# A change to a kernel

A Trainium2 kernel in raw Bass. Each change is traced through the code before it is run; then its result is given, and at the end why.

## The inputs

From the reference program:

~~~python
D_MODEL = 1024
BATCH = 1
SEQ = 512
DEPTH = 1
N_META = 16
D_MIX = 2 * D_MODEL
D_SSD = D_MIX // 2
SSD_HEAD_DIM = 64
SSD_HEADS = D_SSD // SSD_HEAD_DIM
SSD_GROUPS = 2
SSD_HEADS_PER_GROUP = SSD_HEADS // SSD_GROUPS
SSD_STATE = 128
SSD_CONV = 4
SSD_CHUNK = 256
D_XBC = D_SSD + 2 * SSD_GROUPS * SSD_STATE
D_S5 = D_MIX - D_SSD
S5_GROUP_WIDTH = 16
S5_GROUPS = D_S5 // S5_GROUP_WIDTH
S5_STATE = 64
D_FF = 4 * D_MODEL
D_IN_PROJ = D_SSD + D_XBC + SSD_HEADS + D_S5
NORM_EPS = 1e-5
DT_MIN = 0.001
DT_MAX = 0.1
_first_inputs = first_inputs
_narrow_inputs = first_inputs
DEPTH_2 = 2
CTX_LEN = 256
GRID_W = 64
CONV_DIM = 512
CONV_K = 31
NA_HEADS = 8
HEAD_DIM = 64
NA_DIM = NA_HEADS * HEAD_DIM
NA_KH_MAX = 8
NA_KW = 16
ROPE_THETA = 10000.0
FFN_DIM = 2816
FFN_CONV_K = 3
N_BRANCH = 2
EPS = 1e-6
GLU_END = 2 * CONV_DIM
QKV_END = GLU_END + 3 * NA_DIM
IN_DIM = QKV_END + N_BRANCH * D_MODEL
_drawn_inputs = setup_inputs
def setup_inputs(seed=0):
    out = dict(first_inputs(seed))
    for name, value in second_inputs(seed + 1).items():
        if name != "x":
            out[name + "_2"] = value
    return out
def setup_inputs(seed=0):
    import zlib
    import numpy as np
    out = dict(_drawn_inputs(seed))
    spreads = {}
    factors = {'lam_re': 6.675,
     'ctx_2': 2.748,
     'norm1_g_2': 8.0,
     'conv_dw_b_2': 8.0,
     'conv_ln_g_2': 8.0,
     'conv_ln_b_2': 8.0,
     'na_rpb_2': 8.0,
     'norm2_g_2': 6.392,
     'ffn_dw_b_2': 6.896,
     'final_norm_g_2': 2.837}
    for name, (base, spread) in spreads.items():
        noise = np.random.default_rng([zlib.crc32(name.encode()), seed]).standard_normal(out[name].shape)
        drawn = base * np.exp(spread * noise) if base else spread * noise
        out[name] = jnp.asarray(drawn.astype(out[name].dtype))
    for name, factor in factors.items():
        out[name] = (out[name] * factor).astype(out[name].dtype)
    return out
~~~

## The kernel

This version passes the check below. Parts that the changes do not touch are left out, as marked.

~~~python
import math
import numpy as np
import concourse.bass as bass
import concourse.mybir as mybir
from concourse.alu_op_type import AluOpType as ALU
F32 = mybir.dt.float32
F32R = mybir.dt.float32r
ACT = mybir.ActivationFunctionType
AX = mybir.AxisListType
P = 128
DM = 1024
NT = DM // P
SEQ, N_META = 512, 16
# ... lines 14 to 27 left out
CONV, KTAP = 512, 31
PADT = KTAP // 2
# ... lines 30 to 36 left out
R = 4
CREDIT = 4
U_U, U_DT, U_XBC, U_Z = 0, 8, 9, 21
U_OUT1, U_GLU, U_OUT2, U_FF = 29, 37, 53, 61
N_B1 = U_FF + 4 * 16
N_ADA = 2 * 48
U_ADA = U_GLU + R
N_LAYER = 20 + 24 + 8 + 16 + 8 + 16 + 8 + 12 + 8
N_UNITS = N_B1 + 3 * N_LAYER + 8
# ... lines 46 to 48 left out
def vec_layout():
    at = 0
    for name, n in ([("g_mix", 8), ("cw0", 12), ("cw1", 12), ("cw2", 12), ("cw3", 12), ("cb", 12),
                     ("dtb", 1), ("alog", 1), ("dskip", 8), ("g_ssd", 8), ("b_glu", 16), ("g_s5", 8),
                     ("g_mlp", 8), ("g_final", 8), ("gf2", 8), ("c", 16), ("eps5", 1), ("eps6", 1), ("halfpi", 1), ("one", 1)]
                    + [(f"{n}{l}", k) for l in range(2) for n, k in
                       (("bada", 48), ("n1", 8), ("n2", 8), ("dw", 4 * KTAP), ("dwb", 4), ("lng", 4), ("lnb", 4),
# ... lines 56 to 62 left out
class Steps:
    def __init__(self, sem, names, first=0):
        self.sem, self.names, self.n = sem, names, len(names)
        self.first, self.taken = first, 0
    def part(self, passes):
        s = Steps(self.sem, self.names, self.taken)
        self.taken += passes
# ... lines 70 to 72 left out
    def past(self, step, i=0, back=0):
        return (i + (self.first + CREDIT - back)) * self.n + self.names.index(step) + 1
def build(nc, A, out):
    base, K = 16640, 1024
    def at(name, shape, offset, dt=F32):
        assert base + offset + int(np.prod(shape[1:])) * 4 <= 229368, name
        return nc.alloc_sbuf_tensor_at(name, shape, dt, offset=base + offset, align_bytes=4)
# ... lines 80 to 87 left out
    whi = at("whi", [P, R, 8, P], 16 * K, F32R)
    wlo = at("wlo", [P, R, 8, P], 32 * K, F32R)
    O_H, O_HC, O_X = 48 * K, 64 * K, 72 * K
    res = at("res", [P, NT, SEQ], O_H)
    resc = at("resc", [P, NT, CTX], O_HC)
    XB = NT * TM * 4
    xhi = at("xhi", [P, NT, TM], O_X, F32R)
    xlo = at("xlo", [P, NT, TM], O_X + XB, F32R)
    O_HH = O_X + 2 * XB
    O_HL = O_HH + 16 * K
    hhi = at("hhi", [P, NT, SEQ], O_HH, F32R)
    hlo = at("hlo", [P, NT, SEQ], O_HL, F32R)
    O_C = O_HL + 16 * K
# ... lines 101 to 107 left out
    O_KC = O_M + 832 + 256
    kctx = at("kctx", [P, 4, CTX], O_KC)
    vctx = at("vctx", [P, 2, CONV], O_KC + 4 * K)
    SC = O_KC + 8 * K
    ps = nc.alloc_psum_tensor("ps", [P, 8, 512], F32)
# ... lines 113 to 120 left out
    def col(name, k=0):
        return vec[:, bass.ds(VEC[name][0] + k, 1)]
    def colr(name, n, k=0):
        return vec[:, VEC[name][0] + k:VEC[name][0] + k + n]
# ... lines 125 to 128 left out
    acc_free = [sem(f"acc_free{s}") for s in range(R)]
# ... lines 130 to 136 left out
    def loop(eng, n, body):
        if n == 1:
            body(0)
        else:
            with eng.Fori(0, n) as i:
                body(i)
# ... lines 143 to 146 left out
    def split_hi(act, g, i=0, rb=0):
        if g >= N_UNITS:
# ... lines 149 to 153 left out
    def split_lo(pool, g, i=0, rb=0):
        if g >= N_UNITS:
# ... lines 156 to 159 left out
    def pool_units(pool, U, n, per=4):
        def body(i):
            for j in range(per):
                split_lo(pool, U + j + R, i, per // R)
        loop(pool, n, body)
    def act_units(act, U, n, per=4):
# ... lines 166 to 168 left out
        loop(act, min(n, (N_UNITS - R - U) // per), body)
    def pe_unit(pe, g, i, rb, xh, xl, T, nk=8, ready=None, dual=False, wide=False, c0=0):
        s, rnd = slot(g, i, rb)
        pe.wait_ge(lo_done[s], raw_round(g if g < U_GLU else g + R, i, rb) + (1 if g < U_GLU else 0))
        pe.wait_ge(acc_free[s], rnd + 1)
        parts = [(s, 0, T)] if not wide else [(2 * s, 0, T)] if T <= 512 else [(2 * s, 0, HALF), (2 * s + 1, HALF, TM)]
        last = None
        for kt in range(nk):
            if ready is not None:
# ... lines 178 to 188 left out
    def read_out(g, i=0, rb=0, back=0):
        return slot(g, i, rb)[1] + 2 - back
    def all_freed(eng, U):
        for s in range(R):
            eng.wait_ge(acc_free[s], (U - 1 - s) // R + 2 if U > s else 1)
    NS = SC + 32 * K
# ... lines 195 to 202 left out
    def norm_act(act, n, src, T, eps, ready=None, split=True, shift=None, dst=None):
        for kt in range(NT):
            if ready is not None:
# ... lines 206 to 211 left out
        act.activation(flat(o, T), ps[:, 6:8, 0:HALF] if T > 512 else ps[:, 7, 0:T], ACT.Sqrt,
                                  bias=col(eps)).then_inc(n_root.sem, 1)
        if split:
            for kt in range(NT):
                act.wait_ge(n_t.sem, n_t.past("t", hi_before[n] + kt))
                b = shift(kt) if shift else 0.0
                act.activation((dst or (xhi, xlo))[0][:, kt, 0:T], ntt[:, kt % 2, 0:T], ACT.Identity, bias=b).then_inc(n_hi.sem, 1)
# ... lines 219 to 226 left out
    def norm_dve(dve, n, src, T, gain, split=True, shift=None, dst=None):
# ... lines 228 to 237 left out
        dve.reciprocal(r, r)
# ... lines 239 to 268 left out
    xin = at("xin", [P, NT, TM], O_HH)
    cin = at("cin", [P, 2, 3 + TM + 1], O_HH)
    cac = at("cac", [P, 2, TM], O_HH + 8 * (TM + 4))
    zs = at("zs", [P, NT, SEQ], O_HL)
    uT = at("uT", [P, NT, TM], SC)
    xbc = at("xbc", [P, XBC_TILES, NCH * CHUNK], SC + 4 * NT * TM)
# ... lines 275 to 281 left out
    s_conv = steps("conv", "conv")
# ... lines 283 to 295 left out
    def proj_act(act):
        def u_body(i):
            for j in range(4):
                s, rnd = slot(U_U + j, i, 1)
                act.wait_ge(unit_done[s], rnd + 2)
                act.activation(flat(uT[:, i * 4 + j], TM), acc(s, TM), ACT.Copy).then_inc(acc_free[s], 1)
# ... lines 302 to 305 left out
        act.activation(flat(dtx[:, :], TM), ps[0:16, 2 * s:2 * s + 2, 0:HALF], ACT.Identity, bias=col("dtb")[0:16]).then_inc(acc_free[s], 1)
        act.activation(sp1[:, 0:1], col("alog")[0:16], ACT.Exp).then_inc(s_dta.sem, 1)
        split_hi(act, U_DT + R)
        act.wait_ge(s_dtd.sem, s_dtd.past("absneg"))
        act.activation(dty[:, :], dty[:, :], ACT.Exp)
        act.drain()
        act.activation(dty[:, :], dty[:, :], ACT.Ln, bias=1.0).then_inc(s_dta.sem, 1)
        act.wait_ge(s_cz, 1)
        def x_body(i):
            for j in range(4):
# ... lines 316 to 318 left out
                act.wait_ge(s_conv.sem, s_conv.past("conv", m, 2))
                act.activation(flat(cin[:, j % 2, 3:3 + TM], TM), acc(s, TM), ACT.Copy).then_inc(acc_free[s], 1)
                split_hi(act, U_XBC + j + R, i, 1)
                act.wait_ge(s_conv.sem, s_conv.past("conv", m))
                act.activation(xbc[:, m, FRONT:], cac[:, j % 2], ACT.Silu).then_inc(s_xbc.sem, 1)
        loop(act, 3, x_body)
        def z_body(i):
            for j in range(4):
                s, rnd = slot(U_Z + j, i, 1)
                act.wait_ge(unit_done[s], rnd + 2)
                act.activation(zs[:, i * 4 + j], acc(s, SEQ), ACT.Silu).then_inc(acc_free[s], 1)
                split_hi(act, U_Z + j + R, i, 1)
        loop(act, 2, z_body)
    def proj_dve(dve):
# ... lines 333 to 335 left out
        dve.wait_ge(acc_free[U_DT % R], U_DT // R + 2)
# ... lines 337 to 347 left out
        def body(i):
            for j in range(4):
                m = i * 4 + j
                dve.wait_ge(acc_free[(U_XBC + j) % R], read_out(U_XBC + j, i, 1))
                dve.wait_ge(s_xbc.sem, s_xbc.past("x", m, 2))
                o = cac[:, j % 2]
                dve.tensor_scalar(o, cin[:, j % 2, 0:TM], col("cw0", m), col("cb", m), ALU.mult, ALU.add)
                for k in range(1, 4):
                    dve.drain()
                    ins = dve.scalar_tensor_tensor(o, cin[:, j % 2, k:k + TM], col(f"cw{k}", m), o, ALU.mult, ALU.add)
# ... lines 358 to 369 left out
    def ada_dve(dve):
        for l in range(2):
            b = colr(f"bada{l}", 48).unsqueeze(2).to_broadcast([P, 48, 2])
            dve.tensor_tensor(mod[:, l], mod[:, l], b, ALU.add)
        dve.drain()
        for l in range(2):
            for k, off in ((0, 8), (1, 32)):
                g = colr(f"n{k + 1}{l}", 8).unsqueeze(2).to_broadcast([P, 8, 2])
# ... lines 378 to 390 left out
    ce = at("ce", [P, 16, CHUNK], O_H + 8 * K)
    eb = at("eb", [P, 16, CHUNK], O_HH)
# ... lines 393 to 397 left out
    def ssd_pe(pe):
        all_freed(pe, U_OUT1)
        def body(c):
# ... lines 401 to 412 left out
            for h in range(16):
                last = pe.matmul(bc[:, h], ident[0:16, h:h + 1].to_broadcast([16, P]), ads[:, 0], start=True, stop=True)
# ... lines 415 to 427 left out
    def ssd_act(act):
        def body(c):
            act.wait_ge(d_p.sem, d_p.past("bc", c))
            act.wait_ge(d_v.sem, d_v.past("state", c, 1))
            act.activation(eb[:, :], bc, ACT.Exp).then_inc(d_a.sem, 1)
            act.wait_ge(d_v.sem, d_v.past("dl", c))
            act.activation(wd[:, :], wd[:, :], ACT.Exp).then_inc(d_a.sem, 1)
            act.activation(dte[:, :], dte[:, :], ACT.Exp).then_inc(d_a.sem, 1)
        loop(act, NCH, body)
    def ssd_pool(pool):
        def body(c):
# ... lines 439 to 441 left out
            for g in range(2):
                h = slice(8 * g, 8 * g + 8)
                ins = pool.tensor_tensor(ce[:, h], eb[:, h], xc[:, 10 + g].unsqueeze(1).to_broadcast([P, 8, CHUNK]), ALU.mult)
            ins.then_inc(d_g.sem, 1)
        loop(pool, NCH, body)
    def ssd_dve(dve):
# ... lines 448 to 451 left out
        def body(c):
            t = bass.ds(c * CHUNK, CHUNK)
# ... lines 454 to 462 left out
            dve.tensor_tensor(cbm[:, :], ps[:, 3, 0:256].rearrange("p (a b) -> p a b", a=2),
                                      tri.unsqueeze(1).to_broadcast([P, 2, CHUNK]), ALU.mult).then_inc(d_v.sem, 1)
            dve.drain()
            dve.tensor_tensor(xdt[:, :], ps[:, 0:2].rearrange("p a (h d) -> p (a h) d", d=HEAD),
                                      adt[:, 1].unsqueeze(2).to_broadcast([P, 16, HEAD]), ALU.mult).then_inc(d_v.sem, 1)
# ... lines 468 to 473 left out
            dve.tensor_tensor(xe[:, :], xdt[:, :], dte[:, :].unsqueeze(2).to_broadcast([P, 16, HEAD]), ALU.mult).then_inc(d_v.sem, 1)
            for g in range(2):
                h = slice(8 * g, 8 * g + 8)
                ins = dve.tensor_tensor(wd[:, h], wd[:, h], cbm[:, g].unsqueeze(1).to_broadcast([P, 8, CHUNK]), ALU.mult)
            ins.then_inc(d_v.sem, 1)
            dve.wait_ge(d_p.sem, d_p.past("y", c))
            for m in range(8):
                ins = dve.scalar_tensor_tensor(Y[:, m, t], xc[:, m], col("dskip", m),
# ... lines 482 to 484 left out
            dve.tensor_tensor(st[:, :], st[:, :], eb[:, :, CHUNK - 1:].to_broadcast([P, 16, HEAD]), ALU.mult)
# ... lines 486 to 495 left out
    def add_pe(pe, U, n, xh, xl, T, nk=8, ready=None):
        if ready is not None:
# ... lines 498 to 500 left out
    def add_dve(dve, U, n, dst, T, gate=None):
        def body(i):
            for j in range(4):
# ... lines 504 to 507 left out
                if gate is None:
# ... lines 509 to 511 left out
                ins.then_inc(acc_free[s], 1)
        loop(dve, n, body)
        dve.drain()
    Z1, Z2, ZB = O_HC, SC + 4 * NT * TM, O_KC
# ... lines 516 to 560 left out
    def s5_param_act(act):
        act.wait_ge(s_5in, 48)
        act.wait_ge(s_yg.sem, s_yg.past("gated"))
        act.activation(q(LS), q(LS), ACT.Exp).then_inc(e_pa.sem, 1)
        act.wait_ge(e_pv.sem, e_pv.past("ls"))
        act.activation(q(MG), q(X1), ACT.Exp)
        act.activation(q(M8), q(X1), ACT.Exp, scale=8.0).then_inc(e_pa.sem, 1)
        act.wait_ge(e_pv.sem, e_pv.past("angle"))
        act.activation(q(SN), q(RR), ACT.Sin)
        act.activation(q(CN), q(Q1), ACT.Sin, bias=col("halfpi"), scale=-1.0).then_inc(e_pa.sem, 1)
    def s5_param_dve(dve):
# ... lines 572 to 602 left out
        dve.reciprocal(q(DEN), q(DEN))
# ... lines 604 to 614 left out
        wide = lambda x: x.unsqueeze(2).to_broadcast([P, NPAIR, 16])
        cmul(dve, bbar[:, 0], bbar[:, 1], (bc5[:, 0], bc5[:, 1]), (wide(q(CR)), wide(q(CI))), ta, tb)
        for a, n in ((1, 1), (2, 2), (4, 4)):
            ta, tb = (t[:, 0:n * NPAIR].rearrange("p (a b) -> p a b", a=n) for t in (t1, t2))
            b = tuple(pw[:, r, a].unsqueeze(1).to_broadcast([P, n, NPAIR]) for r in range(2))
# ... lines 620 to 627 left out
        while n < NB:
            m = min(n, NB - n)
            for c0 in range(0, m, 16):
                w = min(16, m - c0)
                ta, tb = (t[:, 0:NPAIR * w].rearrange("p (a b) -> p a b", a=NPAIR) for t in (t1, t2))
                b = tuple(q(E8 + r).unsqueeze(2).to_broadcast([P, NPAIR, w]) for r in range(2))
# ... lines 634 to 639 left out
    def s5_dve(dve):
        def body(i):
            pr = bass.ds(i * 4, 4)
# ... lines 643 to 646 left out
            pk = tuple(pw[:, r, 0:8, pr].rearrange("p k q -> p q k").unsqueeze(3).to_broadcast([P, 4, 8, 16]) for r in range(2))
            bb = tuple(bbar[:, r, pr].unsqueeze(2).to_broadcast([P, 4, 8, 16]) for r in range(2))
            cmul(dve, ba[:, 0], ba[:, 1], bb, pk, ta, tb)
            ta, tb = (t[:, 0:576].rearrange("p (q k h) -> p q k h", q=4, k=9) for t in (t1, t2))
            pk = tuple(pw[:, r, 0:9, pr].rearrange("p k q -> p q k").unsqueeze(3).to_broadcast([P, 4, 9, 16]) for r in range(2))
            cc = tuple(bc5[:, 2 + r, pr].unsqueeze(2).to_broadcast([P, 4, 9, 16]) for r in range(2))
# ... lines 653 to 671 left out
            dve.tensor_tensor(dd[:, :], ident[0:16, 0:16].unsqueeze(1).to_broadcast([16, 8, 16]),
                              d5[:, bass.ds(i * 8, 8)].unsqueeze(2).to_broadcast([16, 8, 16]), ALU.mult)
# ... lines 674 to 677 left out
            dve.tensor_copy(dec[:, :, 1:], pm[:, M8, pr].unsqueeze(2).to_broadcast([P, 4, NB - 1]))
# ... lines 679 to 711 left out
            dve.tensor_copy(mod[:, :].rearrange("p l m c -> p (l m c)")[:, bass.ds(i * 24, 24)], ps[:, 3, 0:24]).then_inc(s_ac, 1)
            dve.drain()
        loop(dve, NT, body)
    def s5_pe(pe):
        pe.wait_ge(s_m0, 1)
        all_freed(pe, U_GLU)
# ... lines 718 to 796 left out
    sgl = at("sgl", [P, 2, SEQ], SC + 16 * K)
    s5o = at("s5o", [P, NT, SEQ], SC)
    def pairs_pe(pe, U, n, xh, xl, T):
        loop(pe, n, lambda i: [pe_unit(pe, U + j, i, 1, xh, xl, T) for j in range(4)])
    def glu_act(act):
        act.wait_ge(f_v.sem, f_v.past("lo", NT - 1))
        def body(i):
            for j in range(2):
                split_hi(act, U_GLU + 2 * j + R, i, 1)
                s, rnd = slot(U_GLU + 2 * j + 1, i, 1)
                act.wait_ge(unit_done[s], rnd + 2)
                act.wait_ge(acc_free[(U_GLU + 2 * j) % R], read_out(U_GLU + 2 * j, i, 1, 1))
                act.activation(sgl[:, j], ps[:, s, :], ACT.Sigmoid, bias=col("b_glu", i * 2 + j + 8)).then_inc(acc_free[s], 1)
                split_hi(act, U_GLU + 2 * j + 1 + R, i, 1)
        loop(act, 4, body)
    def glu_dve(dve):
        def body(i):
            for j in range(2):
                s, rnd = slot(U_GLU + 2 * j, i, 1)
                dve.wait_ge(unit_done[s], rnd + 2)
                dve.wait_ge(acc_free[(U_GLU + 2 * j + 1) % R], read_out(U_GLU + 2 * j + 1, i, 1))
                ins = dve.scalar_tensor_tensor(s5o[:, i * 2 + j], ps[:, s, :], col("b_glu", i * 2 + j), sgl[:, j], ALU.add, ALU.mult)
                ins.then_inc(acc_free[s], 1)
            dve.drain()
        loop(dve, 4, body)
    rl = at("rl", [P, 2, SEQ], SC)
    m_v, m_h, m_l = steps("mlp_square", "v"), steps("mlp_hi", "hi"), steps("mlp_lo", "lo")
    rv = at("rv", [P, 2, SEQ], SC + 4 * K)
# ... lines 825 to 836 left out
    def mlp_act(act):
        act.wait_ge(n_hi.sem, n_hi.past("hi", hi_before[NORM["mlp"]] + NT - 1))
        def chunk(c):
            for m in range(8):
                s, rnd = slot(U_FF + m, c, 4)
                act.wait_ge(unit_done[s], rnd + 2)
                act.wait_ge(m_v.sem, m_v.past("v", c * 8 + m, 2))
                ins = act.activation(rl[:, m % 2], ps[:, s, :], ACT.Relu)
                ins.then_inc(acc_free[s], 1)
                split_hi(act, U_FF + m + R, c, 4)
                act.wait_ge(m_v.sem, m_v.past("v", c * 8 + m))
                act.activation(hhi[:, m], rv[:, m % 2], ACT.Copy).then_inc(m_h.sem, 1)
            for m in range(8):
                split_hi(act, U_FF + 8 + m + R, c, 4)
        loop(act, 4, chunk)
    def mlp_dve(dve):
        def chunk(c):
            for m in range(8):
                dve.wait_ge(acc_free[(U_FF + m) % R], read_out(U_FF + m, c, 4))
                dve.wait_ge(m_h.sem, m_h.past("hi", c * 8 + m, 2))
                dve.tensor_tensor(rv[:, m % 2], rl[:, m % 2], rl[:, m % 2], ALU.mult).then_inc(m_v.sem, 1)
                dve.wait_ge(m_h.sem, m_h.past("hi", c * 8 + m))
                dve.tensor_tensor(hlo[:, m], rv[:, m % 2], hhi[:, m].bitcast(F32), ALU.subtract).then_inc(m_l.sem, 1)
                if m % 2:
                    dve.drain()
            for m in range(8):
                s, rnd = slot(U_FF + 8 + m, c, 4)
                dve.wait_ge(unit_done[s], rnd + 2)
                ins = dve.tensor_tensor(res[:, m], res[:, m], ps[:, s, :], ALU.add)
                ins.then_inc(acc_free[s], 1)
            dve.drain()
        loop(dve, 4, chunk)
    qT = at("qT", [P, 4, SEQ], SC)
    kT = at("kT", [P, 4, 6 * P], SC + 8 * K)
# ... lines 871 to 878 stand in the diff
    kcs = at("kcs", [P, CTX], O_HL + 13 * K)
    raw = at("raw", [P, 2, SEQ], O_HL + 8 * K)
# ... lines 881 to 887 stand in the diff
    mlo = at("mlo", [P, NT, SEQ], SC + 16 * K, F32R)
    gt = at("gt", [P, 2 * NT, SEQ], SC)
    mv = at("mv", [P, 2, SEQ], SC + 40 * K)
# ... lines 891 to 898 stand in the diff
    class Pass:
        def __init__(self, key, layer, lat, U):
            self.key, self.l, self.lat, self.U = key, layer, lat, U
            self.bias0 = 64 * layer
            self.T = SEQ if lat else CTX
            self.res = res if lat else resc
            self.ci = 0 if lat else 1
            full, nu = self.U != U_KV, 4 * 2 * (4 if lat else 2)
            def s(name, *names, passes):
                if name not in shared:
                    shared[name] = steps(name, *names)
                return shared[name].part(passes if full or name[:3] in ("qk_", "v_r", "v_t", "v_d") else 0)
            nq = 8 if full else 4
            self.q_p = s("qk_rot", "rot", passes=nq if lat else 0)
            self.q_v = s("qk_done", "q", passes=nq)
            self.v_p, self.v_v = (
# ... lines 915 to 920 stand in the diff
                s(f"attn_{k}", k, passes=nu) for k in ("scores", "max", "exp", "turned", "copied", "values", "out"))
            self.o_p, self.o_a, self.o_v = (s(f"aout_{k}", k, passes=4) for k in ("t", "hi", "lo"))
            self.m_v, self.m_h = s("merge_v", "v", "lo", passes=8), s("merge_h", "hi", passes=8)
            self.f_a, self.f_v, self.f_h = (s("ffn_a", "a", "g", passes=22), s("ffn_v", "h", "lo", passes=22),
                                            s("ffn_s", "silu", "hi", passes=22))
        def src(self, kt):
            return self.res[:, kt, 0:self.T]
        def gain(self, k):
            return lambda kt: gm[:, self.l, k, kt, self.ci:self.ci + 1]
        def modv(self, part):
            return lambda kt: mod[:, self.l, bass.ds(part * 8 + kt, 1), self.ci]
        def norm(self, k):
            return NORM[f"{self.key}{'ab'[k]}"]
    def grid(ap):
        return ap.rearrange("p (r c) -> p c r", r=GH)
    def bycol(ap):
        return ap.rearrange("p (c r) -> p c r", r=GH)
    def inproj_pe(pe, p, glu=True):
        n0 = p.norm(0)
        for kt in range(NT):
            pe.wait_ge(n_lo.sem, n_lo.past("lo", hi_before[n0] + kt))
        if glu:
            loop(pe, 2, lambda i: [pe_unit(pe, p.U + j, i, 1, xhi, xlo, p.T) for j in range(4)])
        Uq, nq = (p.U + 8, 8) if glu else (p.U, 4)
        if glu:
            def qk(i):
                for j in range(4):
                    pe_unit(pe, Uq + j, i, 1, xhi, xlo, p.T)
                    if p.lat:
                        rotate(i, i * 4 + j, j)
            def rotate(i, m, j):
                pe.wait_ge(acc_free[(Uq + j) % R], read_out(Uq + j, i, 1))
                pe.wait_ge(p.q_v.sem, p.q_v.past("q", m, 2))
# ... lines 954 to 959 left out
        for j in range(4):
            pe_unit(pe, Uv + j, 0, 0, xhi, xlo, p.T)
            pe.wait_ge(acc_free[(Uv + j) % R], read_out(Uv + j))
# ... lines 963 to 967 left out
    def inproj_act(act, p, glu=True):
        T = p.T
        if glu:
            def gb(i):
                for j in range(2):
# ... lines 973 to 976 left out
                    act.wait_ge(acc_free[(p.U + 2 * j) % R], read_out(p.U + 2 * j, i, 1, 1))
                    act.activation(gs[:, j, 0:T], ps[:, s, 0:T], ACT.Sigmoid).then_inc(acc_free[s], 1)
                    split_hi(act, p.U + 2 * j + 1 + R, i, 1)
            loop(act, 2, gb)
            def qb(i):
                for j in range(4):
# ... lines 983 to 985 left out
                    act.wait_ge(p.q_v.sem, p.q_v.past("q", m, 2))
                    ins = act.activation(raw[:, j % 2, 0:T], ps[:, s, 0:T], ACT.Copy)
                    ins.then_inc(acc_free[s], 1)
# ... lines 989 to 991 left out
        else:
            for j in range(4):
                s, rnd = slot(p.U + j)
                act.wait_ge(unit_done[s], rnd + 2)
                if j >= 2:
                    act.wait_ge(p.q_v.sem, p.q_v.past("q", j - 2))
                ins = act.activation(raw[:, j % 2, 0:T], ps[:, s, 0:T], ACT.Copy)
                ins.then_inc(acc_free[s], 1)
                split_hi(act, p.U + j + R)
            Uv = p.U + 4
        for j in range(4):
# ... lines 1003 to 1008 left out
            ins.then_inc(acc_free[s], 1)
            split_hi(act, Uv + j + R)
    def inproj_dve(dve, p, glu=True):
        T = p.T
        if glu:
            dve.memset(ub[:, :, 0:PADT], 0.0)
            dve.memset(ub[:, :, PADT + T:2 * PADT + T], 0.0)
            def gb(i):
                for j in range(2):
# ... lines 1018 to 1020 left out
                    dve.wait_ge(acc_free[(p.U + 2 * j + 1) % R], read_out(p.U + 2 * j + 1, i, 1))
                    ins = dve.tensor_tensor(ub[:, m, PADT:PADT + T], ps[:, s, 0:T], gs[:, j, 0:T], ALU.mult)
                    ins.then_inc(acc_free[s], 1)
            loop(dve, 2, gb)
        if p.lat:
            for part, dst in ((0, qT), (1, kT)):
                def qb(j2, part=part, dst=dst):
                    for jj in range(2):
# ... lines 1029 to 1033 left out
                        dve.drain()
                        if part == 0:
                            ins = dve.tensor_tensor(bycol(dst[:, j]), grid(rt[:, 0]), grid(rt[:, 1]), ALU.add)
                        else:
                            for a in range(2):
                                o = dst[:, j, 4 * P * a:4 * P * a + 2 * P].rearrange("p (c r) -> p c r", r=GH)
                                c = slice(32 * a, 32 * a + 32)
                                ins = dve.tensor_tensor(o, grid(rt[:, 0])[:, c], grid(rt[:, 1])[:, c], ALU.add)
                            dve.drain()
                            for m_, (lo, hi) in MIX.items():
                                dve.tensor_copy(dst[:, j, m_ * P:m_ * P + 64], dst[:, j, lo * P:lo * P + 64])
                                ins = dve.tensor_copy(dst[:, j, m_ * P + 64:m_ * P + P], dst[:, j, hi * P + 64:hi * P + P])
                        ins.then_inc(p.q_v.sem, 1)
                        dve.drain()
                loop(dve, 2, qb)
        else:
            for m in range(8 if glu else 4):
                dve.wait_ge(acc_free[(p.U + (8 if glu else 0) + m) % R], read_out(p.U + (8 if glu else 0) + m))
                k = m - 4 if glu else m
                dve.tensor_copy(qT[:, m, 0:T] if k < 0 else kctx[:, k], raw[:, m % 2, 0:T]).then_inc(p.q_v.sem, 1)
        for j in range(4):
            dve.wait_ge(p.v_p.sem, p.v_p.past("t", j))
            v = ps[:, 6 + j % 2, 0:T].rearrange("p (b d) -> p b d", d=P)
            c = slice(j * P, (j + 1) * P)
            if p.lat:
                dve.tensor_copy(vT[:, 0:2, c], v[:, 0:2])
                ins = dve.tensor_copy(vT[:, 4:6, c], v[:, 2:4])
            else:
                ins = dve.tensor_copy(vctx[:, :, c], v)
            ins.then_inc(p.v_v.sem, 1)
        dve.drain()
        if p.lat:
            for m_, (lo, hi) in MIX.items():
# ... lines 1067 to 1083 stand in the diff
            dve.drain()
            ins = dve.tensor_tensor(a, a, co[:, m, 0:T], ALU.add)
        ins.then_inc(p.c_v.sem, 1)
        dve.wait_ge(p.c_p.sem, p.c_p.past("mu"))
        ins = dve.tensor_tensor(cn_(p), co[:, :, 0:T], ps[:, 7, 0:T].unsqueeze(1).to_broadcast([P, 4, T]), ALU.subtract)
        ins.then_inc(p.c_v.sem, 1)
        dve.wait_ge(p.c_a.sem, p.c_a.past("sq"))
        dve.tensor_tensor(a, lsq[:, 0, 0:T], lsq[:, 1, 0:T], ALU.add)
        for m in (2, 3):
            dve.drain()
            ins = dve.tensor_tensor(a, a, lsq[:, m, 0:T], ALU.add)
        ins.then_inc(p.c_v.sem, 1)
        dve.wait_ge(p.c_a.sem, p.c_a.past("root"))
        r = lrs[:, 0:T]
        dve.reciprocal(r, r)
        dve.drain()
        for m in range(4):
            ins = dve.scalar_tensor_tensor(lsq[:, m, 0:T], cn[:, m, 0:T], colr(f"lng{l}", 1, m), r, ALU.mult, ALU.mult)
        ins.then_inc(p.c_v.sem, 1)
        dve.wait_ge(p.c_a.sem, p.c_a.past("hi"))
        dve.tensor_tensor(hlo[:, 0:4, 0:T], cn_(p), hhi[:, 0:4, 0:T].bitcast(F32), ALU.subtract).then_inc(p.c_lo.sem, 1)
    def cn_(p):
        return cn[:, :, 0:p.T]
    def conv_act(act, p):
        T, l = p.T, p.l
        act.wait_ge(p.c_v.sem, p.c_v.past("cen"))
        act.activation(lsq[:, :, 0:T], cn_(p), ACT.Square).then_inc(p.c_a.sem, 1)
        act.wait_ge(p.c_p.sem, p.c_p.past("var"))
        act.activation(lrs[:, 0:T], ps[:, 7, 0:T], ACT.Sqrt, bias=col("eps6")).then_inc(p.c_a.sem, 1)
        act.wait_ge(p.c_v.sem, p.c_v.past("lo"))
        for m in range(4):
            ins = act.activation(cn[:, m, 0:T], lsq[:, m, 0:T], ACT.Silu, bias=colr(f"lnb{l}", 1, m))
        ins.then_inc(p.c_a.sem, 1)
        act.drain()
        act.activation(hhi[:, 0:4, 0:T], cn_(p), ACT.Copy).then_inc(p.c_a.sem, 1)
    def conv_pe(pe, p):
        T = p.T
        pe.wait_ge(p.c_v.sem, p.c_v.past("acc"))
        pe.matmul(ps[:, 7, 0:T], ones512, lmu[:, 0:T], start=True, stop=True).then_inc(p.c_p.sem, 1)
        pe.wait_ge(p.c_v.sem, p.c_v.past("t"))
        pe.matmul(ps[:, 7, 0:T], ones512, lmu[:, 0:T], start=True, stop=True).then_inc(p.c_p.sem, 1)
    def attn(p):
        return (4, SEQ, 4) if p.lat else (2, CTX, 2)
    def attn_pe(pe, p):
        nj, W, nb = attn(p)
        n = 2 * nj
        all_freed(pe, p.U + 20)
        def body(hp):
            pe.wait_ge(p.a_st.sem, p.a_st.past("st", hp))
            def scores(u):
                h, j = u // nj, u % nj
                d = slice(64 * h, 64 * h + 64)
                pe.wait_ge(p.a_exp.sem, p.a_exp.past("exp", hp * n + u, 2))
                qq = qst[d, j * P:(j + 1) * P]
                if p.lat:
                    w0 = WIN_AT[j] * P
                    pe.matmul(ps[:, 4 + u % 2, 0:2 * P], qq, kst[d, w0:w0 + 2 * P], start=True, stop=True)
                    last = pe.matmul(ps[:, 4 + u % 2, 2 * P:W], qq, kcs[d, :], start=True, stop=True)
                else:
                    last = pe.matmul(ps[:, 4 + u % 2, 0:W], qq, kcs[d, :], start=True, stop=True)
                last.then_inc(p.a_s.sem, 1)
            def turn(u):
                pe.wait_ge(p.a_exp.sem, p.a_exp.past("exp", hp * n + u))
                pe.wait_ge(p.a_pt.sem, p.a_pt.past("copied", hp * n + u, 2))
                for b in range(nb):
                    last = pe.transpose(ps[:, 6 + u % 2, b * P:(b + 1) * P], pex[:, u % 2, b * P:(b + 1) * P], ident)
                last.then_inc(p.a_turn.sem, 1)
            def values(u):
                h, j = u // nj, u % nj
                pe.wait_ge(p.a_pt.sem, p.a_pt.past("copied", hp * n + u))
                pe.wait_ge(p.a_out.sem, p.a_out.past("out", hp * n + u, 2))
                for b in range(nb):
                    c = bass.ds(hp * P + 64 * h, 64)
                    v = vctx[:, b - 2 if p.lat else b, c] if (not p.lat or b >= 2) else vT[:, WIN_AT[j] + b, c]
                    last = pe.matmul(ps[:, u % 2, 0:64], pT[:, u % 2, b * P:(b + 1) * P], v, start=b == 0, stop=b == nb - 1)
                last.then_inc(p.a_pv.sem, 1)
            scores(0)
            scores(1)
            for u in range(n + 1):
                if u < n:
                    turn(u)
                if u + 2 < n:
                    scores(u + 2)
                if u:
                    values(u - 1)
        pe.wait_ge(p.v_v.sem, p.v_v.past("v", 3))
        loop(pe, 4, body)
        for m in range(4):
            pe.wait_ge(p.a_out.sem, p.a_out.past("out", 4 * n - 1))
            if m >= 2:
                pe.wait_ge(p.o_v.sem, p.o_v.past("lo", m - 2))
            for j in range(nj):
                last = pe.transpose(ps[:, 6 + m % 2, j * P:(j + 1) * P], osb[:, j, m * P:(m + 1) * P], ident)
            last.then_inc(p.o_p.sem, 1)
        pe.wait_ge(p.o_v.sem, p.o_v.past("lo", 3))
    def attn_act(act, p):
        nj, W, nb = attn(p)
        n = 2 * nj
        act.wait_ge(p.v_p.sem, p.v_p.past("t", 3))
        def body(hp):
            if p.lat:
                act.wait_ge(p.a_max.sem, p.a_max.past("max", hp * n, 1))
# ... lines 1186 to 1194 stand in the diff
                    exps(u + 1)
                act.wait_ge(p.a_turn.sem, p.a_turn.past("turned", hp * n + u))
                act.wait_ge(p.a_pv.sem, p.a_pv.past("values", hp * n + u, 2))
                act.activation(pT[:, u % 2, 0:W], ps[:, 6 + u % 2, 0:W], ACT.Copy).then_inc(p.a_pt.sem, 1)
        loop(act, 4, body)
        for m in range(4):
            act.wait_ge(p.o_p.sem, p.o_p.past("t", m))
            src = ps[:, 6 + m % 2, 0:p.T]
            o = hhi[:, 4 + m, 0:p.T]
            act.activation(grid(o) if p.lat else o, bycol(src) if p.lat else src, ACT.Copy).then_inc(p.o_a.sem, 1)
# ... lines 1205 to 1210 stand in the diff
            if p.lat:
                dve.tensor_copy(kst[:, :], kT[:, hp])
            dve.tensor_copy(kcs[:, :], kctx[:, hp]).then_inc(p.a_st.sem, 1)
            if p.lat:
                dve.wait_ge(s_bias, p.bias0 + (hp + 1) * 16)
            def top(u):
                h, j = u // nj, u % nj
                dve.wait_ge(p.a_s.sem, p.a_s.past("scores", hp * n + u))
                dve.wait_ge(p.a_exp.sem, p.a_exp.past("exp", hp * n + u, 2))
                if p.lat:
# ... lines 1221 to 1235 stand in the diff
                if u + 2 < n:
                    top(u + 2)
                outp(u)
            dve.drain()
# ... lines 1240 to 1245 stand in the diff
                o, h, src = grid(o), grid(h), bycol(src)
            dve.tensor_tensor(o, src, h, ALU.subtract).then_inc(p.o_v.sem, 1)
    def gates_pe(pe, p):
        pe.wait_ge(p.a_out.sem, p.a_out.past("out", 4 * 2 * attn(p)[0] - 1))
        loop(pe, 4, lambda i: [pe_unit(pe, p.U + 20 + j, i, 1, xhi, xlo, p.T) for j in range(4)])
    def gates_act(act, p):
        def body(i):
            for j in range(4):
                s, rnd = slot(p.U + 20 + j, i, 1)
                act.wait_ge(unit_done[s], rnd + 2)
                act.activation(gt[:, i * 4 + j, 0:p.T], ps[:, s, 0:p.T], ACT.Sigmoid).then_inc(acc_free[s], 1)
                split_hi(act, p.U + 20 + j + R, i, 1)
        loop(act, 4, body)
    def merge_pe(pe, p):
        pe.wait_ge(p.c_lo.sem, p.c_lo.past("lo"))
        loop(pe, 2, lambda i: [pe_unit(pe, p.U + 36 + j, i, 1, hhi, hlo, p.T, dual=True) for j in range(4)])
    def merge_act(act, p):
        def body(i):
            for j in range(4):
                m = i * 4 + j
                split_hi(act, p.U + 36 + j + R, i, 1)
                act.wait_ge(p.m_v.sem, p.m_v.past("v", m))
                act.activation(mhi[:, m, 0:p.T], mv[:, j % 2, 0:p.T], ACT.Copy).then_inc(p.m_h.sem, 1)
        loop(act, 2, body)
    def merge_dve(dve, p):
        T = p.T
        all_freed(dve, p.U + 36)
        def body(i):
            for j in range(4):
                m = i * 4 + j
                s, rnd = slot(p.U + 36 + j, i, 1)
                dve.wait_ge(unit_done[s], rnd + 2)
                gc, ga = gt[:, m, 0:T], gt[:, m + NT, 0:T]
                dve.tensor_tensor(gc, ps[:, s, 0:T], gc, ALU.mult)
                dve.tensor_tensor(ga, ps[:, s + R, 0:T], ga, ALU.mult).then_inc(acc_free[s], 1)
# ... lines 1281 to 1286 left out
    def ffn_units(p):
        U = p.U + 52
# ... lines 1289 to 1295 left out
        for U, D, t0, n in ffn_units(p):
# ... lines 1297 to 1300 left out
    def ffn_act(act, p):
        T, l = p.T, p.l
        for U, D, t0, n in ffn_units(p):
            def body(i):
                for j in range(2):
                    t = i * 2 + (t0 + j)
                    for k, name in enumerate("ag"):
# ... lines 1308 to 1310 left out
                        act.activation(fa[:, j, k, 0:T], ps[:, s, 0:T], ACT.Identity,
                                                 scale=col(f"fw1{l}", t + 22 * k), bias=col(f"fb{l}", t + 22 * k)).then_inc(p.f_a.sem, 1)
                        split_hi(act, U + 2 * j + k + R, i, 1)
                    act.wait_ge(acc_free[(U + 2 * j + 1) % R], read_out(U + 2 * j + 1, i, 1))
# ... lines 1315 to 1319 left out
    def ffn_dve(dve, p, last=False):
        T, l = p.T, p.l
        for U, D, t0, n in ffn_units(p):
            def body(i):
                for j in range(2):
                    t = i * 2 + (t0 + j)
                    for k, name in enumerate("ag"):
# ... lines 1327 to 1329 left out
                        dve.scalar_tensor_tensor(o[:, 1:T], ps[:, s, 0:T - 1], col(f"fw0{l}", t + 22 * k), o[:, 1:T], ALU.mult, ALU.add)
                        dve.drain()
                        ins = dve.scalar_tensor_tensor(o[:, 0:T - 1], ps[:, s, 1:T], col(f"fw2{l}", t + 22 * k), o[:, 0:T - 1], ALU.mult, ALU.add)
                        ins.then_inc(acc_free[s], 1)
# ... lines 1334 to 1340 left out
    passes = [Pass("c0", 0, False, N_B1), Pass("l0", 0, True, N_B1 + N_LAYER),
              Pass("c1", 1, False, U_KV), Pass("l1", 1, True, U_KV + 8)]
    assert N_UNITS == U_KV + 8 + N_LAYER
    added = {"c0b": N_B1 + 44, "c1a": N_B1 + N_LAYER - 8, "l0b": N_B1 + N_LAYER + 44,
# ... lines 1345 to 1347 left out
    def ready_of(name):
        def ready(eng, kt):
# ... lines 1350 to 1353 left out
            else:
                eng.wait_ge(acc_free[(added[name] + kt) % R], read_out(added[name] + kt))
        return ready
    def norm_all(eng, p, k):
        name = p.key + "ab"[k]
# ... lines 1359 to 1365 left out
    g1 = lambda name: (lambda kt: colr(name, 1, kt))
    rsrc = lambda kt: res[:, kt]
    with nc.Block() as setup:
        @setup.gpsimd
        def _(pool):
            for s in every_steps:
                s.credit(pool)
            for s in range(R):
                pool.nop().then_inc(unit_done[s], 1)
                pool.nop().then_inc(acc_free[s], 1)
            pool.nop().then_inc(f_d, 128)
    with nc.Block() as block:
        @block.sync
        def _(sp):
# ... lines 1380 to 1400 left out
            segment(U_ADA, U_ADA, N_B1 - U_ADA)
            segment(N_B1, N_B1, N_LAYER)
            segment(N_B1 + N_LAYER, N_B1, N_LAYER)
            segment(U_KV, N_B1 + N_LAYER + 12, 8)
            segment(U_KV + 8, N_B1 + N_LAYER, N_LAYER)
# ... lines 1406 to 1409 left out
        def _(pe):
# ... lines 1411 to 1421 left out
            pairs_pe(pe, U_GLU, 4, hhi, hlo, SEQ)
# ... lines 1423 to 1427 left out
            for p in passes:
                full = p.key != "c1"
# ... lines 1430 to 1441 left out
        def _(act):
            act.wait_ge(s_cst, 32)
            act.activation(cs[:, :], colr("c", 16).rearrange("p (k c) -> p k c", c=2), ACT.Silu).then_inc(s_cs, 1)
# ... lines 1445 to 1462 left out
            norm_act(act, NORM["s5"], lambda kt: s5o[:, kt], SEQ, "eps5", ready=lambda e, kt: e.wait_ge(acc_free[(U_GLU + 2 * kt) % R], read_out(U_GLU + 2 * kt)))
            act_units(act, U_OUT2, 2)
            norm_act(act, NORM["mlp"], rsrc, SEQ, "eps5", ready=lambda e, kt: e.wait_ge(acc_free[(U_OUT2 + kt) % R], read_out(U_OUT2 + kt)))
            mlp_act(act)
            norm_act(act, NORM["final1"], rsrc, SEQ, "eps5", ready=lambda e, kt: e.wait_ge(acc_free[(N_B1 - 8 + kt) % R], read_out(N_B1 - 8 + kt)), split=False)
            act.dma_start(resc[:, :], A["ctxT"]).then_inc(s_c, 16)
            for p in passes:
                full = p.key != "c1"
# ... lines 1471 to 1480 left out
            norm_act(act, NORM["final2"], rsrc, SEQ, "eps6", ready=lambda e, kt: e.wait_ge(acc_free[(N_UNITS - 8 + kt) % R], read_out(N_UNITS - 8 + kt)), split=False)
        @block.vector
        def _(dve):
# ... lines 1484 to 1486 left out
            proj_dve(dve)
            ssd_dve(dve)
            norm_dve(dve, NORM["ssd"], ysrc, SEQ, g1("g_ssd"), dst=(hhi, hlo))
            dve.wait_ge(s_x, 16)
            add_dve(dve, U_OUT1, 2, res, SEQ)
            s5_param_dve(dve)
            s5_dve(dve)
            ada_dve(dve)
            glu_dve(dve)
            norm_dve(dve, NORM["s5"], lambda kt: s5o[:, kt], SEQ, g1("g_s5"))
            add_dve(dve, U_OUT2, 2, res, SEQ)
            norm_dve(dve, NORM["mlp"], rsrc, SEQ, g1("g_mlp"))
            mlp_dve(dve)
            norm_dve(dve, NORM["final1"], rsrc, SEQ, g1("g_final"), split=False)
            dve.drain()
            for p in passes:
                full = p.key != "c1"
                norm_all("dve", p, 0)(dve)
                inproj_dve(dve, p, full)
                if full:
                    attn_dve(dve, p)
                    conv_dve(dve, p)
                    merge_dve(dve, p)
                    add_dve(dve, p.U + 44, 2, p.res, p.T, gate=p.modv(2))
                    norm_all("dve", p, 1)(dve)
                    ffn_dve(dve, p)
            norm_dve(dve, NORM["final2"], rsrc, SEQ, g1("gf2"), split=False)
        @block.gpsimd
        def _(pool):
            for g in range(R):
                split_lo(pool, g)
            pool_units(pool, U_U, 2)
            split_lo(pool, U_DT + R)
# ... lines 1520 to 1526 stand in the diff
    c[:, CONST["ident"]:][:, :P] = np.eye(P)
    c[:, CONST["ones"]:][:, :P] = 1 / DM
    c[:, CONST["ones512"]:][:, :P] = 1 / CONV
    c[:, CONST["tri"]:][:, :P] = i[:, None] <= i[None, :]
    r = np.zeros((P, P))
    for m in range(P):
        if m % 32 < 16:
            r[m + 16, m] = -1
        else:
            r[m - 16, m] = 1
    c[:, CONST["rot"]:][:, :P] = r
    half = DH // 2
    inv = (np.float32(10000.0) ** (-np.arange(0, half, 2, dtype=np.float32) / half)).astype(np.float32)
    t = np.arange(SEQ)
    pos = np.where((i % DH < half)[:, None], (t // GW)[None], (t % GW)[None]).astype(np.float32)
    ang = (pos * inv[i % 16][:, None]).astype(np.float32)
    c[:, CONST["cos"]:][:, :SEQ] = np.cos(ang)
    c[:, CONST["sin"]:][:, :SEQ] = np.sin(ang)
    c[0:16, CONST["keep"]:] = np.arange(NCH * CHUNK) % CHUNK != 0
    return c
def tiles(w):
    k, m = w.shape
    return w.reshape(k // P, P, m // P, P).transpose(2, 1, 0, 3)
def unit_stream(a):
    units = []
    def add(w):
        w = w.reshape(P, -1)
        if w.shape[1] < 8 * P:
            w = np.concatenate([w, np.zeros((P, 8 * P - w.shape[1]), w.dtype)], 1)
        units.append(w)
    w = a["w_in"][0]
    o_dt = DM + XBC_TILES * P
    dt = np.concatenate([w[:, o_dt:o_dt + 16], np.zeros((DM, P - 16), w.dtype)], 1)
# ... lines 1560 to 1576 left out
    assert len(units) == N_B1
    for l in range(2):
# ... lines 1579 to 1584 left out
        co, na = tiles(a["w_conv_out_2"][l]), tiles(a["w_na_out_2"][l])
        for m in range(20, 36):
            add(w[m])
        for m in range(NT):
            add(np.concatenate([co[m], na[m]], 1))
# ... lines 1590 to 1599 left out
def packed_vectors(a):
# ... lines 1601 to 1606 left out
    for name, key in (("g_mix", "g_mix"), ("cb", "conv_b"), ("g_ssd", "g_ssd"), ("b_glu", "b_glu"), ("g_s5", "g_s5"), ("g_mlp", "g_mlp")):
        put(name, a[key][0])
# ... lines 1609 to 1620 left out
    for l in range(2):
# ... lines 1622 to 1624 left out
        put(f"dw{l}", a["conv_dw_2"][l])
        put(f"dwb{l}", a["conv_dw_b_2"][l])
# ... lines 1627 to 1674 left out
~~~

## The check

Each version is built for the chip and then run in the instruction-level simulator with its race detector on. The run must end, and the outputs must be finite and agree with the reference within bounds. A version can fail by a data race, a semaphore race, a deadlock, NaN or inf, wrong values, a read of memory that it has not written, or a refusal by the build. The simulator fills memory that was never written with NaN and refuses most reads of bytes that still belong to an earlier tile. The race detector takes semaphore waits and drains, with what follows from them, as order. Queue order serves between TensorE's matmuls and transposes, except in the row-tile case below; on another engine it does not order a compute instruction's write after an earlier compute instruction's read, whatever the distance. It also counts as data races, when nothing orders them, two engines on one PSUM bank and 32-partition quadrant, reads included; two matmuls from different row tiles of one tiling mode into one bank and quadrant; and two Pool instructions in which different Q7 cores both read or both write the same 16 partitions, the cores being counted from each operand's start partition. A wait on an engine's compute instruction covers its earlier compute instructions. Most reads of SBUF or PSUM bytes last written under another tensor's name are refused, padding included.

## Change 1, to the kernel above

~~~diff
--- before.py
+++ after.py
@@ -871,8 +871,9 @@
     vT = at("vT", [P, 6, CONV], SC + 20 * K)
     pex = at("pex", [P, 2, SEQ], O_HH)
     pT = at("pT", [P, 2, SEQ], O_HH + 4 * K)
+    ct = at("ct", [P, SEQ], O_HL + 14 * K)
     osb = at("osb", [P, 4, CONV], SC + 40 * K + 768)
-    sm = at("sm", [P, 3, 2], SC + 48 * K + 768)
+    sm = at("sm", [P, 3, 4], SC + 48 * K + 768)
     biasb = at("biasb", [P, 2, 4, 2 * P], O_HH + 8 * K)
     qst = at("qst", [P, SEQ], O_HL + 8 * K)
     kst = at("kst", [P, 6 * P], O_HL + 10 * K)
@@ -881,7 +882,7 @@
     rt = at("rt", [P, 2, SEQ], O_HL + 12 * K)
     vraw = at("vraw", [P, 2, SEQ], O_HH + 8 * K)
     ub = at("ub", [P, 4, SEQ + 2 * PADT], SC + 32 * K)
-    co = at("co", [P, 4, SEQ], O_HH)
+    co = at("co", [P, 4, SEQ], O_HL)
     cn = at("cn", [P, 4, SEQ], SC + 32 * K)
     gs = at("gs", [P, 2, SEQ], O_HH + 8 * K)
     mhi = at("mhi", [P, NT, SEQ], SC, F32R)
@@ -891,8 +892,8 @@
     fa = at("fa", [P, 2, 2, SEQ], SC)
     fs = at("fs", [P, 2, 2, SEQ], SC + 8 * K)
     lsq = at("lsq", [P, 4, SEQ], SC + 40 * K)
-    lmu = at("lmu", [P, SEQ], O_HL)
-    lrs = at("lrs", [P, SEQ], O_HL + 2 * K)
+    lmu = at("lmu", [P, SEQ], O_HH)
+    lrs = at("lrs", [P, SEQ], O_HH + 2 * K)
     s_bias = sem("attn_bias_landed")
     shared = {}
     U_KV = N_B1 + 2 * N_LAYER
@@ -915,6 +916,7 @@
                 s("v_turned", "t", passes=4), s("v_done", "v", passes=4))
             self.c_v = s("conv_v", "acc", "cen", "t", "lo", passes=1)
             self.c_a, self.c_p = s("conv_a", "sq", "root", "y", "hi", passes=1), s("conv_p", "mu", "var", passes=1)
+            self.c_g = s("conv_taps", "conv", passes=KTAP - 1)
             self.c_lo = s("conv_lo", "lo", passes=1)
             self.a_st = s("attn_staged", "st", passes=4)
             self.a_s, self.a_max, self.a_exp, self.a_turn, self.a_pt, self.a_pv, self.a_out = (
@@ -1067,17 +1069,29 @@
                 dve.tensor_copy(vT[0:64, m_], vT[0:64, lo])
                 dve.tensor_copy(vT[64:P, m_], vT[64:P, hi])
             dve.drain()
+    def conv_pool(pool, p):
+        T, l = p.T, p.l
+        pool.wait_ge(acc_free[(p.U + 6) % R], read_out(p.U + 6))
+        pool.wait_ge(p.q_v.sem, p.q_v.past("q", 7))
+        for m in range(2):
+            pool.tensor_scalar(co[:, m, 0:T], ub[:, m, 0:T], colr(f"dw{l}", 1, m), colr(f"dwb{l}", 1, m), ALU.mult, ALU.add)
+        def tap(k):
+            for m in range(2):
+                o = co[:, m, 0:T]
+                pool.drain()
+                pool.tensor_tensor(ct[:, 0:T], ub[:, m, bass.ds(k + 1, T)], col(f"dw{l}", k * 4 + 4 + m).to_broadcast([P, T]), ALU.mult)
+                pool.drain()
+                ins = pool.tensor_tensor(o, o, ct[:, 0:T], ALU.add)
+            ins.then_inc(p.c_g.sem, 1)
+        loop(pool, KTAP - 1, tap)
+        pool.drain()
+    def conv_tap(dve, p, k):
+        for m in (2, 3):
+            o = co[:, m, 0:p.T]
+            dve.scalar_tensor_tensor(o, ub[:, m, bass.ds(k, p.T)], col(f"dw{p.l}", k * 4 + m), o, ALU.mult, ALU.add)
     def conv_dve(dve, p):
         T, l = p.T, p.l
-        for m in range(4):
-            dve.tensor_scalar(co[:, m, 0:T], ub[:, m, 0:T], col(f"dw{l}", m), col(f"dwb{l}", m), ALU.mult, ALU.add)
-        dve.drain()
-        def tap(k):
-            for m in range(4):
-                o = co[:, m, 0:T]
-                dve.scalar_tensor_tensor(o, ub[:, m, bass.ds(k + 1, T)], col(f"dw{l}", k * 4 + 4 + m), o, ALU.mult, ALU.add)
-            dve.drain()
-        loop(dve, KTAP - 1, tap)
+        dve.wait_ge(p.c_g.sem, p.c_g.past("conv", KTAP - 2))
         a = lmu[:, 0:T]
         dve.tensor_tensor(a, co[:, 0, 0:T], co[:, 1, 0:T], ALU.add)
         for m in (2, 3):
@@ -1186,9 +1200,9 @@
                 act.dma_start(biasb[:, :], A["attn_bias"][p.l, hp]).then_inc(s_bias, 16)
             def exps(u):
                 act.wait_ge(p.a_max.sem, p.a_max.past("max", hp * n + u))
-                act.wait_ge(p.a_out.sem, p.a_out.past("out", hp * n + u, 2))
-                act.activation(pex[:, u % 2, 0:W], ps[:, 4 + u % 2, 0:W], ACT.Exp, bias=sm[:, 0, u % 2:u % 2 + 1],
-                               accum_out=sm[:, 1, u % 2:u % 2 + 1]).then_inc(p.a_exp.sem, 1)
+                act.wait_ge(p.a_out.sem, p.a_out.past("out", hp * n + u, 4))
+                act.activation(pex[:, u % 2, 0:W], ps[:, 4 + u % 2, 0:W], ACT.Exp, bias=sm[:, 0, u % 4:u % 4 + 1],
+                               accum_out=sm[:, 1, u % 4:u % 4 + 1]).then_inc(p.a_exp.sem, 1)
             exps(0)
             for u in range(n):
                 if u + 1 < n:
@@ -1205,6 +1219,11 @@
     def attn_dve(dve, p):
         nj, W, nb = attn(p)
         n = 2 * nj
+        for m in (2, 3):
+            dve.tensor_scalar(co[:, m, 0:p.T], ub[:, m, 0:p.T], colr(f"dw{p.l}", 1, m), colr(f"dwb{p.l}", 1, m), ALU.mult, ALU.add)
+        for k in range(1, KTAP - 28):
+            dve.drain()
+            conv_tap(dve, p, k)
         def body(hp):
             dve.wait_ge(p.a_s.sem, p.a_s.past("scores", hp * n, 1))
             dve.tensor_scalar(qst[:, 0:p.T], qT[:, hp, 0:p.T], DH ** -0.5, None, ALU.mult)
@@ -1221,15 +1240,19 @@
                     w = ps[:, 4 + u % 2, 0:2 * P]
                     dve.tensor_tensor(w, w, biasb[:, h, j], ALU.add)
                     dve.drain()
-                dve.tensor_reduce(sm[:, 0, u % 2:u % 2 + 1], ps[:, 4 + u % 2, 0:W], AX.X, ALU.max, negate=True).then_inc(p.a_max.sem, 1)
+                dve.tensor_reduce(sm[:, 0, u % 4:u % 4 + 1], ps[:, 4 + u % 2, 0:W], AX.X, ALU.max, negate=True).then_inc(p.a_max.sem, 1)
             def outp(u):
                 h, j = u // nj, u % nj
                 dve.wait_ge(p.a_exp.sem, p.a_exp.past("exp", hp * n + u))
-                dve.reciprocal(sm[:, 2, u % 2:u % 2 + 1], sm[:, 1, u % 2:u % 2 + 1])
+                dve.reciprocal(sm[:, 2, u % 4:u % 4 + 1], sm[:, 1, u % 4:u % 4 + 1])
+                for k in range(u * 7 // n, (u + 1) * 7 // n):
+                    if k > u * 7 // n:
+                        dve.drain()
+                    conv_tap(dve, p, hp * 7 + (k + KTAP - 28))
                 dve.drain()
                 dve.wait_ge(p.a_pv.sem, p.a_pv.past("values", hp * n + u))
                 dve.tensor_scalar(osb[:, j, bass.ds(hp * P + 64 * h, 64)], ps[:, u % 2, 0:64],
-                                               sm[:, 2, u % 2:u % 2 + 1], None, ALU.mult).then_inc(p.a_out.sem, 1)
+                                               sm[:, 2, u % 4:u % 4 + 1], None, ALU.mult).then_inc(p.a_out.sem, 1)
             top(0)
             top(1)
             for u in range(n):
@@ -1240,6 +1263,8 @@
         loop(dve, 4, body)
         for m in range(4):
             dve.wait_ge(p.o_a.sem, p.o_a.past("hi", m))
+            if m == 3:
+                dve.wait_ge(p.c_g.sem, p.c_g.past("conv", KTAP - 2))
             src = ps[:, 6 + m % 2, 0:p.T]
             o, h = hlo[:, 4 + m, 0:p.T], hhi[:, 4 + m, 0:p.T].bitcast(F32)
             if p.lat:
@@ -1520,7 +1545,14 @@
             pool_units(pool, U_XBC, 5)
             ssd_pool(pool)
             pool_units(pool, U_OUT1, 2)
-            pool_units(pool, U_GLU, (N_UNITS - R - U_GLU) // R)
+            pool_units(pool, U_GLU, (N_B1 - U_GLU) // R)
+            for p in passes:
+                if p.key == "c1":
+                    pool_units(pool, p.U, 2)
+                else:
+                    pool_units(pool, p.U, 5)
+                    conv_pool(pool, p)
+                    pool_units(pool, p.U + 20, 24 if p is passes[-1] else 25)
 def consts():
     c = np.zeros((P, NCONST), np.float32)
     i = np.arange(P)
~~~

### Trace

1. Hunks in order.
 - `ct` is new at O_HL+14K (2K). `sm` grows to [P,3,4].
 - `co` moves from O_HH to O_HL (8K).
 - `lmu` and `lrs` move from O_HL to O_HH and O_HH+2K.
 - `c_g` is a new semaphore, "conv_taps", with 30 passes.
 - `conv_pool` is new (tiles 0 and 1 on Pool), as is `conv_tap` (tiles 2 and 3 on DVE). `conv_dve` loses its tap loop and gains a wait.
 - `exps` waits on `out` with back 4 and uses `sm` slot u%4.
 - `attn_dve` gains a prologue (taps 0 to 2) and taps inside `outp`. `top` and `outp` use u%4.
 - The `hlo` write for m==3 waits on `c_g`.
 - The Pool program is cut up per pass.

2. Pool unit count. N_B1 = 61+64 = 125, N_LAYER = 120, N_UNITS = 125+360+8 = 493. The old loop ran (493-4-37)//4 = 113 trips. The new ones run 88//4 = 22, then 5+25 for c0, 5+25 for l0, 2 for c1 and 5+24 for l1: 22+30+30+2+29 = 113. Starts: c0 at 125, l0 at 245, c1 at 365, l1 at 373. Each begins where the previous stopped, and all are 1 mod 4 as U_GLU = 37 is, so slots and rounds match the single loop.

3. Can Pool inside `conv_pool` stall the others into a cycle? Before it, `pool_units(pool, p.U, 5)` splits p.U+4 to p.U+23, so every glu, qk and v unit (p.U to p.U+19) has its low half. `conv_pool` waits on `read_out(p.U + 6)` and `past("q", 7)`, which need only units up to p.U+15. Gates units from p.U+24 wait for Pool, but the convolution needs no gate. DVE's wait at m==3 needs only Pool's taps. The graph has no cycle; the inner waits of `split_lo` are left out, though their order over units is unchanged.

4. Value of `c_g`. n = 1 and the credit is 4 (the crediting is left out but serves every Steps). `past("conv", 29)` = 29+first+4+1 = first+34. After 30 trips of the first pass the count is 34; the second has first = 30 and needs 64. c1 takes 0 passes, because "con" is not in the exempt list, and runs no convolution. Only Pool increments it, so there is no ambiguity.

5. Is `ub` whole before Pool reads it? Even glu units are freed by DVE after `ub[:, m, PADT:PADT + T]` is written; the last even unit is p.U+6. The pad memsets are earlier DVE instructions, covered by that wait. DVE's own prologue follows the `dve.drain()` that closes `inproj_dve`. Largest index: k = 29 gives ds(30, 512), ending at 542 = 512+30. In bounds. The `dw` columns in `vec` reach Pool through the same chain, since DVE and ACT computed from `vec` earlier.

6. `ct` bytes O_HL+14K to 16K are the second half of `rt` (12K to 16K) and `hlo[:,7]`. The rotary sums read `rt` before their `q` increment, and Pool waits for q 7. In a context pass `rt` is unused. `kcs` ends at 14K. The attention output writes `hlo[:,7]` at m==3, precisely where the `c_g` wait is set. Previous PE readers of `hlo` finished before the acc_free count Pool awaits, as matmuls complete in program order. Closed.

7. `co` at O_HL to +8K is `hlo[:,0:4]`. During attention `raw`, `qst`, `kst`, `kcs` and `ct` begin at 8K, and the output stage writes `hlo[:,4:8]`, also above 8K. `hlo[:,0:4]` is next written at the end of `conv_dve`, after the `cen` read of `co`, with the round trip cen → sq ordering it. Closed.

8. `lmu`/`lrs` at O_HH to +4K lie on `pex` and `hhi[:,0:2]`. DVE writes `lmu` after the last `out`, which followed `values`, `copied` and `turned`, so PE is finished with `pex`. ACT writes `lrs` after `var`. `hhi[:,0:4]` is written by ACT after `lo`, by which point DVE has consumed `lrs` and PE `lmu`. Both are written under their own names first.

9. `cn` (SC+32K) lies on `ub`. `cen` writes `cn` after the `c_g` wait, hence after Pool's reads; DVE's own tap reads precede `acc`, which PE's `mu` and DVE's wait cover. `lsq` at SC+40K touches the tail of `ub[:,3]` and `osb`; ACT waits for `cen` and had waited for the `t` transposes. `gt` ends at SC+32K, so gates do not reach `ub`.

10. Pool's hazards. Each trip: drain, write `ct`, drain, `o += ct`, then drain before tile 1 rewrites `ct`. The next trip starts with a drain, as does the first after the two initial writes. All operands start on partition 0 and are SBUF fp32; no PSUM is touched, as the Trainium skill's PSUM page requires of GpSimd. `to_broadcast([P, T])` on a [P,1] column is the 2-D form used with `ident`.

11. DVE tap coverage. Prologue: tap 0 plus `range(1, 3)`, so taps 1 and 2, each after a drain. Inside: hp*7+k+3 with k 0 to 6 and hp 0 to 3 gives 3 to 30. n = 8: u = 0 takes none, u = 1 to 7 one each. n = 4: 1, 2, 2, 2. All 31 taps occur once.

12. Is tap 3 ordered after tap 2? No explicit drain is printed between the prologue and `body`. The `kcs` copy after tap 2 increments `a_st`; PE's `scores` waits on it; DVE's `top` waits on `scores`. That wait covers the earlier DVE writes. Later taps are separated by the inner drain, or by the drain after each `outp` group. Closed.

13. Does back 4 expose `pex`? `exps(v)` overwrites `pex[v%2]`, read by `turn(v-2)`. ACT issues exps(u+1), then waits for `turned` u; before exps(v) it has already waited for turned v-2. At the next hp, turned n-1 has passed. The `out` wait was redundant for `pex`. `pT` and banks 0 and 1 keep their own waits.

14. `sm` slots. exps(4) needs first+5, i.e. out 0 done, so `sm[:,1,0]` has been read by its reciprocal. top(4) writes `sm[:,0,0]` after exp 2, hence after exp 0 read it. The reciprocal of u = 4 overwrites `sm[:,2,0]` after several drains past out 0. n is 8 or 4, so u%4 continues across hp. `sm` grows 24 bytes, beginning after `lsq` ends and where `osb` ends.

15. Weighing. The riskiest new accesses are `exps` without the out u-2 wait, closed by the `turned` wait, and `ct` over `rt` and `hlo[:,7]`, closed by `past("q", 7)` and the m==3 wait. No fault stands; residual doubt lies in lines left out (`split_lo`, the PE and ACT order per pass, the semaphore total). The forecast is that the version passes.

Verdict before the run: it passes the check (chance of passing: 86 in 100).

### Result

The version passed the check.

## Why change 1 passed

A near version failed with a data race:

~~~text
RaceCondition: Single-core race (core 0)
WRITE(hlo_57) without proper synchronization with prior op READ(ct_124) which is Pool instruction #273, but this WRITE is only synchronized with Pool instructions through #160.
Prior Instruction I-17837 :  PL TensorTensor out=[dt.float32@co_135_set:[[2048, 128], [1, 256]]] in=[dt.float32@co_135_set:[[2048, 128], [1, 256]], dt.float32@ct_124_set:[[512, 128], [1, 256]]] op=AluOpType.add 
[cut]
~~~

From that version to this one:

~~~diff
--- before.py
+++ after.py
@@ -1264,4 +1264,6 @@
         for m in range(4):
             dve.wait_ge(p.o_a.sem, p.o_a.past("hi", m))
+            if m == 3:
+                dve.wait_ge(p.c_g.sem, p.c_g.past("conv", KTAP - 2))
             src = ps[:, 6 + m % 2, 0:p.T]
             o, h = hlo[:, 4 + m, 0:p.T], hhi[:, 4 + m, 0:p.T].bitcast(F32)
~~~

The place most easily broken is `ct`, Pool's product buffer. `ct = at("ct", [P, SEQ], O_HL + 14 * K)` takes 2 KiB, exactly `hlo[:,7]`. In the output stage DVE writes `hlo[:, 4 + m, 0:p.T]`, so m = 3 lands on `ct`, which Pool may still be reading in its last taps. The added `dve.wait_ge(p.c_g.sem, p.c_g.past("conv", KTAP - 2))` under `if m == 3` holds DVE until all 30 tap trips have counted: 34 in the first pass, 4 of them credit. The last increment sits on the last add, the last reader of `ct`.

The near version lacks only those two lines. Its message pairs a WRITE to `hlo` with Pool's `TensorTensor` reading `ct_124`, the `o += ct` add, and says that WRITE is ordered only with Pool through #160 while the read is #273. The write's index is cut off; m = 3 is likely, since only that tile shares bytes with `ct`. The width of 256 makes it a context pass. There the only DVE wait on `c_g` stood in `conv_dve`, which DVE runs after `attn_dve`, too late. The deciding rule, from the check and the message, is that a write must be ordered after another engine's earlier read of the same bytes by a wait, or by what follows from waits and drains.

On a chip. No chip run of this version is shown, and a pass in the simulator leaves that open.

The trace in hindsight. The forecast was right. Step 6 decided it: it put `ct` on the second half of `rt` and on `hlo[:,7]`, and named the m==3 wait as what closes it, the very lines the near version lacks. Steps 4 and 7 support it: 30 trips plus credit 4 give 34, and `hlo[:,0:4]` is next written after `co` has been read. The unit count, 22+30+30+2+29 = 113, the tap split and the `sm` slots recount correctly. Steps 3 and 15 lean on the left-out `split_lo` and the per-pass order on PE and ACT; the pass settles those doubts for the simulator.

To carry over. When work moves to another engine and its scratch buffer overlays a tile that a different engine writes later, find the first such write and check that a wait on the last scratch read stands before it, not only before the use of the result.
